# A change to a kernel

A Trainium2 kernel in Tile. Each change is traced through the code before it is run; then its result is given, and at the end why.

## The inputs

From the reference program:

~~~python
D_MODEL = 2048
BATCH = 1
SEQ = 256
DEPTH = 1
DEC_BATCH = 8
DEC_SEQ = 8
PAST_LEN = 2048
PAGE_SIZE = 128
N_HEADS = 4
D_QK = 256
D_V = 512
D_MLSTM = N_HEADS * D_V
D_CONV = D_MODEL
CONV_W = 31
D_FF = 5632
CHUNK = 128
LN_EPS = 1e-5
ALPHA = (2.0 * DEPTH) ** 0.25
BETA = (8.0 * DEPTH) ** -0.25
_SIZES = (N_HEADS * D_QK, N_HEADS * D_QK, D_MLSTM, D_MLSTM, N_HEADS, N_HEADS,
          D_CONV, D_CONV, D_MODEL, D_MODEL)
D_IN = int(sum(_SIZES))
SPLIT_IDX = [int(s) for s in np.cumsum(_SIZES)[:-1]]
kernel_name = "hybrid_mlstm_conformer_decoder_step"
_first_inputs = setup_inputs
_narrow_inputs = setup_inputs
~~~

The reference program's inputs, by name, type and shape:

~~~text
x_prompt: float32 [1, 256, 2048]
x_sample: float32 [8, 8, 2048]
state_C: float32 [1, 8, 4, 256, 512]
state_n: float32 [1, 8, 4, 256]
state_m: float32 [1, 8, 4]
cache_conv: float32 [1, 8, 30, 2048]
ffn1_w1: float32 [1, 2048, 5632]
ffn1_w3: float32 [1, 2048, 5632]
ffn1_w2: float32 [1, 5632, 2048]
ln1_g: float32 [1, 2048]
ln1_b: float32 [1, 2048]
w_in: float32 [1, 2048, 14344]
b_igate: float32 [1, 4]
b_fgate: float32 [1, 4]
mh_norm_g: float32 [1, 2048]
conv_w: float32 [1, 31, 2048]
conv_b: float32 [1, 2048]
conv_ln_g: float32 [1, 2048]
conv_ln_b: float32 [1, 2048]
w_out: float32 [1, 2048, 2048]
ln2_g: float32 [1, 2048]
ln2_b: float32 [1, 2048]
ffn2_w1: float32 [1, 2048, 5632]
ffn2_w3: float32 [1, 2048, 5632]
ffn2_w2: float32 [1, 5632, 2048]
ln3_g: float32 [1, 2048]
ln3_b: float32 [1, 2048]
~~~

## The kernel

This version passes the check below.

~~~python
import collections
import functools
import numpy as np
import concourse.bass as bass
import concourse.tile as tile
from concourse import mybir
F32 = mybir.dt.float32
F32R = mybir.dt.float32r
AF = mybir.ActivationFunctionType
ALU = mybir.AluOpType
P = 128
D = 2048
KD = D // P
DFF = 5632
KF = DFF // P
SEQ = 256
NB = 8
NS = 8
TS = NB * NS
T = SEQ + TS
H = 4
DQK = 256
DV = 512
CW = 31
HIST = CW - 1
EPS = 1e-5
ALPHA = 2.0 ** 0.25
NQ = 4
QH = KF // NQ
CB = 8
PB = 4
SEGW = HIST + NS
Q0, K0, V0, O0, A0, G0, GA0, GB0 = 0, 8, 16, 32, 48, 64, 80, 96
GATE_COL = 2 * H * DQK + 2 * H * DV
def w_in_schedule():
    def qkv(h):
        return ([("q", 2 * h + j) for j in range(2)] + [("k", 2 * h + j) for j in range(2)]
                + [("v", 4 * h + j) for j in range(4)])
    def oga(h):
        return [x for j in range(4) for x in (("o", 4 * h + j), ("ga", 4 * h + j))]
    others = qkv(0) + qkv(1) + oga(0) + qkv(2) + oga(1) + qkv(3)
    groups = [[("a", 0), ("g", 0), ("a", 1), ("g", 1)]]
    steps = range(2, KD)
    done = 0
    for n, i in enumerate(steps):
        groups += [[("a", i)], [("g", i)]]
        upto = len(others) * (n + 1) // len(steps)
        groups += [[x] for x in others[done:upto]]
        done = upto
    tail = oga(2) + [("gb", j) for j in range(KD)] + oga(3)
    return groups + [[x] for x in tail]
W_IN_BASE = {"q": Q0, "k": K0, "v": V0, "o": O0, "a": A0, "g": G0, "ga": GA0, "gb": GB0}
def ffn_schedule():
    out = []
    for q in range(NQ):
        f0 = q * QH
        rest = list(range(f0, f0 + QH))
        if q == 0:
            out.append(("up", q, rest[:2]))
            rest = rest[2:]
        out += [("up", q, [f]) for f in rest]
        out += [("down", q, [m]) for m in range(KD)]
    return out
def w_out_schedule():
    return [[0, 1, 2, 3]] + [[m] for m in range(4, KD)]
def block_order():
    order = []
    def ffn(n):
        for kind, q, ms in ffn_schedule():
            if kind == "up":
                order.extend((f"ffn{n}_w{j}", k, m) for k in range(KD) for m in ms for j in (1, 3))
            else:
                order.extend((f"ffn{n}_w2", k, m) for m in ms for k in range(q * QH, (q + 1) * QH))
    ffn(1)
    for group in w_in_schedule():
        order.extend(("w_in", k, W_IN_BASE[x] + i) for k in range(KD) for x, i in group)
    for ms in w_out_schedule():
        order.extend(("w_out", k, m) for k in range(KD) for m in ms)
    ffn(2)
    return order
PARAMS = ["ln1_g", "ln1_b", "conv_b", "conv_ln_g", "conv_ln_b", "mh_norm_g", "ln2_g", "ln2_b", "ln3_g", "ln3_b"]
ROWS = 32 + H
R_M, R_K, R_E, R_W, R_N = 0, T, 2 * T, 3 * T, 1024
C_ID, C_TRI, C_BTRI, C_PICK, C_GATE, C_SEL = 0, 128, 256, 320, 352, 360
C_N = C_SEL + H * P
class Stream:
    AHEAD = 3
    RAW_AHEAD = 3
    def __init__(self, nc, pool, src, n_blocks):
        self.nc, self.pool, self.src = nc, pool, src
        self.n_chunks, self.n_parts = n_blocks // CB, n_blocks // PB
        self.raw, self.parts = {}, {}
        self.next_raw = self.next_split = 0
        self.i = 0
    def load(self, pieces=1):
        c = self.next_raw
        self.next_raw += 1
        t = self.pool.tile([P, CB * P], F32, tag="wraw", name="wraw", bufs=4)
        n = CB * P // pieces
        for i in range(pieces):
            s = slice(i * n, (i + 1) * n)
            self.nc.sync.dma_start(out=t[:, s], in_=self.src[c][:, s])
            yield
        self.raw[c] = t
    def _split(self, p):
        nc = self.nc
        c, j = divmod(p, CB // PB)
        raw = self.raw[c][:, j * PB * P:(j + 1) * PB * P]
        if (j + 1) * PB == CB:
            del self.raw[c]
        hi = self.pool.tile([P, PB * P], F32R, tag="whi", name="whi", bufs=5)
        lo = self.pool.tile([P, PB * P], F32R, tag="wlo", name="wlo", bufs=5)
        nc.scalar.activation(hi, raw, AF.Copy)
        nc.vector.tensor_tensor(out=lo, in0=raw, in1=hi.bitcast(F32), op=ALU.subtract)
        self.parts[p] = (hi, lo)
    def advance(self, p):
        while self.next_raw < min(p // (CB // PB) + self.RAW_AHEAD + 1, self.n_chunks):
            for _ in self.load():
                pass
        while self.next_split < min(p + self.AHEAD + 1, self.n_parts):
            self._split(self.next_split)
            self.next_split += 1
    def get(self):
        p, j = divmod(self.i, PB)
        if j == 0:
            self.parts.pop(p - 1, None)
            self.advance(p)
        self.i += 1
        hi, lo = self.parts[p]
        s = slice(j * P, (j + 1) * P)
        return hi[:, s], lo[:, s]
class Kernel:
    TICK = 4
    def __init__(self, tc, a):
        self.tc, self.nc, self.a = tc, tc.nc, a
        self.lanes = [collections.deque() for _ in range(4)]
        self.blocks = 0
    def later(self, gen, lane=0):
        self.lanes[lane].append(gen)
    def step(self, lane):
        if lane:
            try:
                next(lane[0])
            except StopIteration:
                lane.popleft()
    def tick(self):
        for lane in self.lanes:
            self.step(lane)
    def drain(self, lanes, done):
        while not done():
            assert any(self.lanes[i] for i in lanes)
            for i in lanes:
                self.step(self.lanes[i])
    def t(self, name, dtype=F32, shape=None):
        return self.tp.tile(shape or [P, T], dtype, tag="t", name=name)
    def acc(self, n=T):
        return self.ps.tile([P, n], F32, tag="acc", name="acc", bufs=5)
    def sm(self, shape, name):
        return self.ps.tile(shape, F32, tag="sm", name=name, bufs=3)
    def mm3(self, ps, block, xh, xl, first, last):
        hi, lo = block
        mm = self.nc.tensor.matmul
        mm(ps, hi, xh, start=first, stop=False)
        mm(ps, hi, xl, start=False, stop=False)
        mm(ps, lo, xh, start=False, stop=last)
    def gemm(self, accs, xs):
        n = len(xs)
        for k, (xh, xl) in enumerate(xs):
            for ps in accs:
                self.mm3(ps, self.stream.get(), xh, xl, k == 0, k == n - 1)
                self.blocks += 1
                if self.blocks % self.TICK == 0:
                    self.tick()
    def col(self, name, k):
        i = PARAMS.index(name) * KD + k
        return self.par[:, i:i + 1]
    def scol(self, name, factor, k):
        return self.scaled[name, factor][:, k:k + 1]
    def rsqrt(self, r, v):
        nc = self.nc
        t = self.t("rsq")
        nc.scalar.activation(t, v, AF.Ln)
        nc.scalar.activation(r, t, AF.Exp, scale=-0.5)
        nc.scalar.activation(t, r, AF.Square)
        nc.vector.tensor_tensor(out=t, in0=t, in1=v, op=ALU.mult)
        return nc.vector.scalar_tensor_tensor(out=r, in0=t, scalar=-3.0, in1=r, op0=ALU.add, op1=ALU.mult)
    def tanh_half(self, x, bias=None):
        t = self.t("th")
        self.nc.scalar.activation(t, x, AF.Tanh, scale=0.5, **({} if bias is None else {"bias": bias}))
        return t
    def sigmoid(self, x, bias=None):
        t = self.tanh_half(x, bias)
        self.nc.vector.tensor_scalar(t, t, 0.5, 0.5, op0=ALU.mult, op1=ALU.add)
        return t
    def preload_log(self):
        self.tc.keep_in_program_order(self.nc.scalar.preload_act_table_set("natural_log_exp_and_others"))
    def split(self, x, names=("xh", "xl")):
        nc = self.nc
        hi, lo = self.t(names[0], F32R), self.t(names[1], F32R)
        nc.scalar.activation(hi, x, AF.Copy)
        nc.vector.tensor_tensor(out=lo, in0=x, in1=hi.bitcast(F32), op=ALU.subtract)
        return hi, lo
    def total(self, ps, n, x, start=True, stop=True):
        for i, part in enumerate(self.split(x)):
            self.nc.tensor.matmul(ps, self.one_r[n], part, start=start and i == 0, stop=stop and i == 1)
    def ahead(self, j, z, name):
        nc = self.nc
        hi, lo = (self.t(x, F32R, [P, T + 2]) for x in ("eh", "el"))
        g = self.col(name + "_g", j)
        nc.scalar.activation(hi[:, :T], z, AF.Copy, scale=g)
        nc.vector.scalar_tensor_tensor(out=lo[:, :T], in0=z, scalar=g, in1=hi[:, :T].bitcast(F32), op0=ALU.mult, op1=ALU.subtract)
        for x, src in zip((hi, lo), self.gb[name]):
            nc.vector.tensor_copy(x[:, T:], src[:, j, :].bitcast(F32))
        return hi, lo
    def normed(self, ps, norm):
        nc = self.nc
        w = self.mp.tile([P, 2], F32, tag="w2", name="w2", bufs=4)
        nc.vector.tensor_copy(w, ps[:, T:])
        t = self.t("late")
        nc.vector.tensor_tensor(out=t, in0=ps[:, :T], in1=norm.r, op=ALU.mult)
        nc.vector.scalar_tensor_tensor(out=t, in0=norm.mr, scalar=w[:, 0:1], in1=t, op0=ALU.mult, op1=ALU.subtract)
        nc.scalar.activation(t, t, AF.Identity, scale=0.5, bias=w[:, 1:2])
        return t
    def first_group(self, count, norm, name):
        accs = [self.acc(T + 2) for _ in range(count)]
        ys = []
        def tiles():
            for k in range(KD):
                ys.append(self.affine_split(*norm.scaled(k, name)))
                norm.z[k] = None
                yield
        self.later(tiles(), 1)
        self.gemm(accs, norm.early)
        self.drain((1,), lambda: len(ys) == KD)
        norm.early.clear()
        return [self.normed(ps, norm) for ps in accs], ys
    def joined(self, x, name):
        t = self.t(name)
        hi, lo = x
        self.nc.gpsimd.tensor_tensor(out=t, in0=hi.bitcast(F32), in1=lo.bitcast(F32), op=ALU.add)
        return t
    def build(self):
        tc, nc, a = self.tc, self.nc, self.a
        with (
            tc.tile_pool(name="const", bufs=1) as cp,
            tc.tile_pool(name="w", bufs=2) as wp,
            tc.tile_pool(name="t", bufs=72) as tp,
            tc.tile_pool(name="m", bufs=2) as mp,
            tc.tile_pool(name="ps", bufs=2, space=bass.MemoryType.PSUM) as ps,
        ):
            self.tp, self.mp, self.ps = tp, mp, ps
            st = self.stream = Stream(nc, wp, a["wst"], len(block_order()))
            xs = []
            def x(n):
                k = len(xs)
                n = min(n, KD - k)
                raw = mp.tile([P, n * T], F32, tag="c0", name="xraw", bufs=3)
                nc.sync.dma_start(out=raw, in_=a["xT"][:, k * T:(k + n) * T])
                xs.extend(self.split(raw[:, i * T:(i + 1) * T]) for i in range(n))
            x(1)
            for _ in st.load(CB // PB):
                x(1)
            while len(xs) < KD:
                if st.next_raw <= st.RAW_AHEAD:
                    for _ in st.load():
                        pass
                x(2 if len(xs) < 7 else 3)
            self.consts(cp)
            norm = self.ffn(1, xs)
            mix, ys = self.mixer(norm)
            norm = self.out_proj(mix, ys)
            self.last_norm(self.ffn(2, None, norm))
    def consts(self, cp):
        nc, a = self.nc, self.a
        cst = cp.tile([P, C_N], F32, name="cst")
        nc.sync.dma_start(out=cst, in_=a["cst"])
        self.ident = cst[:, C_ID:C_ID + P]
        self.tri = cst[:, C_TRI:C_TRI + P]
        self.btri = cst[:TS, C_BTRI:C_BTRI + TS]
        self.pick = cst[:, C_PICK:C_PICK + NB // 2 * NS]
        self.pick_g = cst[:4 * H, C_GATE:C_GATE + 2 * H]
        self.par = cp.tile([P, len(PARAMS) * KD], F32, name="par")
        nc.sync.dma_start(out=self.par, in_=a["par"])
        self.cw = cp.tile([P, KD, CW], F32, name="cw")
        nc.sync.dma_start(out=self.cw, in_=a["cw"])
        self.wg = cp.tile([P, KD, 2 * H], F32, name="wg")
        nc.sync.dma_start(out=self.wg, in_=a["wg"])
        self.gbias = cp.tile([P, 2 * H], F32, name="gbias")
        nc.sync.dma_start(out=self.gbias, in_=a["gbias"].partition_broadcast(P))
        self.n0 = cp.tile([P, H, 2, NB], F32, name="n0")
        nc.sync.dma_start(out=self.n0, in_=a["n0"])
        self.m0 = cp.tile([H, NB], F32, name="m0")
        nc.sync.dma_start(out=self.m0, in_=a["m0"])
        self.nn = cp.tile([P, H, 2, 1 + NB], F32, name="nn")
        self.ones = cp.tile([P, P], F32, name="ones")
        nc.vector.memset(self.ones, 1.0)
        self.mean_d = cp.tile([P, P], F32, name="mean_d")
        nc.vector.memset(self.mean_d, 1.0 / D)
        self.minus_mean = cp.tile([P, P], F32, name="minus_mean")
        nc.vector.memset(self.minus_mean, -1.0 / D)
        self.one_r = {}
        for n in (1, D, D // 2, DV):
            self.one_r[n] = cp.tile([P, P], F32R, name=f"one_{n}")
            nc.vector.tensor_scalar(self.one_r[n], self.ones, 1.0 / n, None, op0=ALU.mult)
        self.gb = {}
        for n in ("ln1", "ln2"):
            i = PARAMS.index(n + "_g")
            src = self.par[:, i * KD:(i + 2) * KD].rearrange("p (c k) -> p k c", c=2)
            hi, lo = (cp.tile([P, KD, 2], F32R, name=f"{n}_{x}") for x in ("hi", "lo"))
            nc.scalar.activation(hi, src, AF.Copy)
            nc.vector.tensor_tensor(out=lo, in0=src, in1=hi.bitcast(F32), op=ALU.subtract)
            self.gb[n] = hi, lo
        self.scaled = {}
        for f, names in (-0.5, [n for n in PARAMS if n.endswith("_g")]), (-0.125, ["mh_norm_g"]), (0.5, ["conv_ln_b"]):
            for n in names:
                if (n, f) not in self.scaled and not (n == "mh_norm_g" and f == -0.5):
                    t = cp.tile([P, KD], F32, name=f"{n}_scaled")
                    i = PARAMS.index(n) * KD
                    nc.vector.tensor_scalar(t, self.par[:, i:i + KD], f, None, op0=ALU.mult)
                    self.scaled[n, f] = t
        self.ident_r = cp.tile([P, P], F32R, name="ident_r")
        nc.vector.tensor_copy(self.ident_r, self.ident)
        self.sel = cp.tile([ROWS, H * P], F32R, name="sel")
        nc.vector.tensor_copy(self.sel, cst[:ROWS, C_SEL:C_SEL + H * P])
    def ffn(self, n, xs, norm=None):
        nc = self.nc
        z = [None] * KD
        hs = {}
        new = Norm(self, z, EPS / ALPHA ** 2, "ln1" if n == 1 else None, KD)
        for kind, q, ms in ffn_schedule():
            if kind == "up":
                if xs is None:
                    accs, xs = self.first_group(2 * len(ms), norm, "ln2")
                else:
                    accs = [self.acc() for _ in range(2 * len(ms))]
                    self.gemm(accs, xs)
                for j, f in enumerate(ms):
                    s = self.t("s")
                    nc.scalar.activation(s, accs[2 * j], AF.Silu)
                    hh = self.t("h")
                    nc.vector.tensor_tensor(out=hh, in0=s, in1=accs[2 * j + 1], op=ALU.mult)
                    hs[f] = self.split(hh, ("hh", "hl"))
                    if f == KF - 1:
                        self.preload_log()
                continue
            m, = ms
            if q == 0:
                z[m] = self.joined(xs[m], "z")
            ps = self.acc()
            self.gemm([ps], [hs[f] for f in range(q * QH, (q + 1) * QH)])
            nc.vector.scalar_tensor_tensor(out=z[m], in0=ps, scalar=0.5 / ALPHA, in1=z[m], op0=ALU.mult, op1=ALU.add)
            if q == NQ - 1:
                if m == 0:
                    xs.clear()
                new.add(m)
            if m == KD - 1:
                for f in range(q * QH, (q + 1) * QH):
                    del hs[f]
        new.finish()
        return new
    def last_norm(self, norm):
        nc = self.nc
        by_pe, by_pool = (0, 4, 8, 12), (3, 7, 11, 15)
        z, d = norm.z, {}
        def centre(k):
            eng = nc.gpsimd if k in by_pool else nc.vector
            eng.tensor_tensor(out=z[k], in0=z[k], in1=norm.mean, op=ALU.subtract)
            d[k] = z[k]
        with self.tc.issue_after(norm.sums.ins):
            for k in by_pe:
                d[k] = self.acc()
                nc.tensor.matmul(d[k], self.ident, z[k], start=True, stop=False)
                nc.tensor.matmul(d[k], self.minus_mean, norm.s, start=False, stop=True)
        for k in (3, 7, 1):
            centre(k)
        with self.tc.issue_after(norm.var.ins):
            for k in (2, 5, 6, 9, 11, 15):
                centre(k)
        first = None
        for k in list(d) + [k for k in range(KD) if k not in d]:
            with self.tc.issue_after((norm.last if k in d else first).ins):
                if k not in d:
                    centre(k)
                eng = nc.gpsimd if k in by_pool else nc.vector
                mul = eng.tensor_tensor(out=z[k], in0=d[k], in1=norm.r, op=ALU.mult)
                if eng is nc.vector and first is None:
                    first = mul
                g, b = self.scol("ln3_g", -0.5, k), self.col("ln3_b", k)
                if k % 3 == 1:
                    nc.vector.tensor_scalar(z[k], z[k], g, b, op0=ALU.mult, op1=ALU.add)
                else:
                    nc.scalar.activation(z[k], z[k], AF.Identity, scale=g, bias=b)
                nc.sync.dma_start(out=self.a["yT"][k], in_=z[k])
    def affine_split(self, u, b):
        nc = self.nc
        hi, lo = self.t("xh", F32R), self.t("xl", F32R)
        nc.scalar.activation(hi, u, AF.Identity, bias=b)
        nc.vector.scalar_tensor_tensor(out=lo, in0=u, scalar=b, in1=hi.bitcast(F32), op0=ALU.add, op1=ALU.subtract)
        return hi, lo
    def gates_product(self, ys):
        nc, mp = self.nc, self.mp
        w = mp.tile([P, KD, 2, 2 * H], F32R, tag="wgp", name="wgp", bufs=1)
        nc.scalar.activation(w[:, :, 0, :], self.wg, AF.Copy)
        nc.vector.tensor_tensor(out=w[:, :, 1, :], in0=self.wg, in1=w[:, :, 0, :].bitcast(F32), op=ALU.subtract)
        g8 = self.acc()[:4 * H, :]
        for k, parts in enumerate(ys):
            for i, x in enumerate(parts):
                nc.tensor.matmul(g8, w[:, k].rearrange("p i h -> p (i h)"), x, start=k + i == 0, stop=k == KD - 1 and i == 1)
        self.later(self.gates(g8))
    def gates(self, g8):
        nc, mp = self.nc, self.mp
        mm = nc.tensor.matmul
        row = lambda name: self.t(name)[:H, :]
        grow = self.t("grow")[:4 * H, :]
        nc.scalar.activation(grow, g8, AF.Copy)
        yield
        tp = self.sm([P, 3, 2 * H], "gt")
        for i, n in enumerate((P, P, TS)):
            mm(tp[:n, i, :], grow[:, i * P:i * P + n], self.pick_g, start=True, stop=True)
        gt = mp.tile([P, 3, 2 * H], F32, tag="gt", name="gt", bufs=1)
        nc.vector.memset(gt, 0.0)
        gb = self.gbias.unsqueeze(1).to_broadcast([P, 3, 2 * H])
        for sl in (np.s_[:, 0:2, :], np.s_[:TS, 2:3, :]):
            nc.vector.tensor_tensor(out=gt[sl], in0=tp[sl], in1=gb[sl], op=ALU.add)
        ig, fg = gt[:, :, 0:H], gt[:, :, H:2 * H]
        sp = mp.tile([P, 3, H], F32, tag="sp", name="sp", bufs=1)
        nc.scalar.activation(sp, fg, AF.Abs)
        nc.scalar.activation(sp, sp, AF.Exp, scale=-1.0)
        nc.scalar.activation(sp, sp, AF.Ln, bias=1.0)
        lf = mp.tile([P, 3, H], F32, tag="lf", name="lf", bufs=1)
        nc.vector.scalar_tensor_tensor(out=lf, in0=fg, scalar=0.0, in1=sp, op0=ALU.min, op1=ALU.subtract)
        yield
        yield
        bp = self.sm([P, 3, H], "bp")
        mm(bp[:, 0, :], self.tri, lf[:, 0, :], start=True, stop=True)
        mm(bp[:, 1, :], self.ones, lf[:, 0, :], start=True, stop=False)
        mm(bp[:, 1, :], self.tri, lf[:, 1, :], start=False, stop=True)
        mm(bp[:TS, 2, :], self.btri, lf[:TS, 2, :], start=True, stop=True)
        b = mp.tile([P, 3, H], F32, tag="b", name="b", bufs=1)
        acol = mp.tile([P, 3, H], F32, tag="acol", name="acol", bufs=1)
        for sl in (np.s_[:, 0:2, :], np.s_[:TS, 2, :]):
            nc.vector.tensor_copy(b[sl], bp[sl])
            nc.vector.tensor_tensor(out=acol[sl], in0=ig[sl], in1=b[sl], op=ALU.subtract)
        yield
        yield
        ap_, bp_ = self.sm([H, T], "arow"), self.sm([H, T], "brow")
        for i, n in enumerate((P, P, TS)):
            nc.tensor.transpose(ap_[:, i * P:i * P + n], acol[:n, i, :], self.ident[:n, :n])
            nc.tensor.transpose(bp_[:, i * P:i * P + n], b[:n, i, :], self.ident[:n, :n])
        arow, brow = row("arow"), row("brow")
        nc.scalar.activation(brow, bp_, AF.Copy)
        nc.vector.tensor_copy(arow, ap_)
        yield
        seg = lambda x: x.rearrange("h (g e) -> h g e", e=NS)
        cur, s = arow, 1
        while s < SEQ:
            new = row("mrow")
            if s < NS:
                nc.vector.tensor_copy(new, cur)
                o3, n3 = seg(cur[:, SEQ:]), seg(new[:, SEQ:])
                nc.vector.tensor_tensor(out=n3[:, :, s:], in0=o3[:, :, s:], in1=o3[:, :, :NS - s], op=ALU.max)
            else:
                nc.vector.tensor_copy(new[:, :s], cur[:, :s])
                nc.vector.tensor_copy(new[:, SEQ:], cur[:, SEQ:])
            nc.vector.tensor_tensor(out=new[:, s:SEQ], in0=cur[:, s:SEQ], in1=cur[:, :SEQ - s], op=ALU.max)
            cur = new
            s *= 2
            yield
        rows = mp.tile([H, R_N], F32, tag="c0", name="rows", bufs=3)
        mrow, wk, em, wr = (rows[:, o:o + n] for o, n in ((R_M, T), (R_K, T), (R_E, T), (R_W, TS)))
        m0b = self.m0.unsqueeze(2).to_broadcast([H, NB, NS])
        nc.vector.tensor_scalar(mrow[:, :SEQ], cur[:, :SEQ], 0.0, None, op0=ALU.max)
        nc.vector.tensor_tensor(out=seg(mrow[:, SEQ:]), in0=seg(cur[:, SEQ:]), in1=m0b, op=ALU.max)
        nc.vector.tensor_scalar(wk[:, :SEQ], arow[:, :SEQ], mrow[:, SEQ - 1:SEQ], None, op0=ALU.subtract)
        last = seg(mrow[:, SEQ:])[:, :, NS - 1:].to_broadcast([H, NB, NS])
        nc.vector.tensor_tensor(out=seg(wk[:, SEQ:]), in0=seg(arow[:, SEQ:]), in1=last, op=ALU.subtract)
        nc.scalar.activation(wk, wk, AF.Exp)
        nc.vector.tensor_tensor(out=em, in0=brow, in1=mrow, op=ALU.add)
        mnew = mp.tile([H, 1 + NB], F32, tag="mnew", name="mnew", bufs=1)
        nc.vector.tensor_copy(mnew[:, 0:1], em[:, SEQ - 1:SEQ])
        nc.vector.tensor_copy(mnew[:, 1:], seg(em[:, SEQ:])[:, :, NS - 1])
        nc.scalar.activation(em, em, AF.Exp, scale=-1.0)
        nc.vector.tensor_tensor(out=seg(wr), in0=m0b, in1=seg(mrow[:, SEQ:]), op=ALU.subtract)
        nc.scalar.activation(wr, wr, AF.Exp)
        yield
        parts = mp.tile([ROWS, R_N], F32R, tag="parts", name="parts", bufs=1)
        nc.vector.memset(parts.bitcast(F32), 0.0)
        nc.scalar.activation(parts[:H], rows, AF.Copy)
        nc.vector.tensor_tensor(out=parts[32:32 + H], in0=rows, in1=parts[:H].bitcast(F32), op=ALU.subtract)
        self.acol, self.rows = acol, parts
        yield
        nc.sync.dma_start(out=self.a["m_new"], in_=mnew)
    def conv(self, i, acc_a, acc_g, done):
        nc, mp, a = self.nc, self.mp, self.a
        pu = mp.tile([P, HIST + SEQ], F32, tag="pu", name="pu", bufs=2)
        nc.gpsimd.memset(pu[:, :HIST], 0.0)
        us = mp.tile([P, NB, SEGW], F32, tag="us", name="us", bufs=2)
        nc.sync.dma_start(out=us[:, :, :HIST], in_=a["cache"][i])
        sg = self.sigmoid(acc_g)
        three = lambda x: x.rearrange("p (g e) -> p g e", e=NS)
        nc.vector.tensor_tensor(out=pu[:, HIST:], in0=sg[:, :SEQ], in1=acc_a[:, :SEQ], op=ALU.mult)
        nc.vector.tensor_tensor(out=us[:, :, HIST:], in0=three(sg[:, SEQ:]), in1=three(acc_a[:, SEQ:]), op=ALU.mult)
        y = self.t("cy")
        srcs = lambda w: (pu[:, w:w + SEQ], us[:, :, w:w + NS])
        outs = lambda x: (x[:, :SEQ], three(x[:, SEQ:]))
        yield
        for out, src in zip(outs(y), srcs(0)):
            nc.scalar.activation(out, src, AF.Identity, scale=self.cw[:, i, 0:1], bias=self.col("conv_b", i))
        yield
        for w in range(1, CW):
            tap = self.cw[:, i, w:w + 1]
            if i % 2:
                x = mp.tile([P, T], F32, tag="tap", name="tap", bufs=2)
                for out, src in zip(outs(x), srcs(w)):
                    nc.scalar.activation(out, src, AF.Copy, scale=tap)
                nc.gpsimd.tensor_tensor(out=y, in0=y, in1=x, op=ALU.add)
            else:
                for out, src in zip(outs(y), srcs(w)):
                    nc.vector.scalar_tensor_tensor(out=out, in0=src, scalar=tap, in1=out, op0=ALU.mult, op1=ALU.add)
            yield
            if w == 3:
                nc.sync.dma_start(out=a["conv_p"][i], in_=pu[:, SEQ:])
                nc.sync.dma_start(out=a["conv_s"][i], in_=us[:, :, NS:])
        done(y)
    def twofold(self, x, inner):
        nc = self.nc
        c = self.mp.tile([P, NB, 2, 2, NS], F32R, tag="cat", name="cat", bufs=3)
        hi, lo = (c[:, :, :, 0, :], c[:, :, :, 1, :]) if inner else (c[:, :, 0, :, :], c[:, :, 1, :, :])
        x4 = x.rearrange("p (g e) -> p g e", e=NS).unsqueeze(2).to_broadcast([P, NB, 2, NS])
        nc.scalar.activation(hi, x4, AF.Copy)
        nc.vector.tensor_tensor(out=lo, in0=x4, in1=hi.bitcast(F32), op=ALU.subtract)
        return c.rearrange("p b i j e -> p (b i j e)")
    def head(self, h, q, k, v):
        nc, mp, a = self.nc, self.mp, self.a
        mm = nc.tensor.matmul
        seg = lambda x: x.rearrange("p (g e) -> p g e", e=NS)
        c0 = {}
        def load(b):
            if b < NB:
                c0[b] = mp.tile([P, 2, DV], F32, tag="c0", name="c0", bufs=3)
                nc.sync.dma_start(out=c0[b], in_=a["C0"][b, h])
        rb = mp.tile([P, R_N], F32, tag="rb", name="rb", bufs=1)
        for c in range(0, R_N, 512):
            pb = self.sm([P, 512], "pb")
            mm(pb, self.sel[:, h * P:(h + 1) * P], self.rows[:, c:c + 512], start=True, stop=True)
            nc.scalar.activation(rb[:, c:c + 512], pb, AF.Copy)
        mb, wk, em, wi = (rb[:, o:o + n] for o, n in ((R_M, T), (R_K, T), (R_E, T), (R_W, TS)))
        wc = seg(wi)[:, :, NS - 1]
        load(0)
        yield
        dt = mp.tile([P, 448], F32, tag="dt", name="dt", bufs=1)
        for c0_, c1, t0, n, i in ((0, 256, 0, P, 0), (256, 384, P, P, 1), (384, 448, SEQ, TS, 2)):
            nc.vector.tensor_scalar(dt[:n, c0_:c1], mb[:n, t0:t0 + c1 - c0_], self.acol[:n, i, h:h + 1], 0.0, op0=ALU.subtract, op1=ALU.max)
        sp = self.sm([P, 448], "sp")
        for c0_, c1, t0, s0, n in ((0, 256, 0, 0, P), (256, 384, P, P, P), (384, 448, SEQ, SEQ, TS)):
            for j in range(2):
                mm(sp[:n, c0_:c1], k[j][:, s0:s0 + n], q[j][:, t0:t0 + c1 - c0_], start=j == 0, stop=j == 1)
        nc.scalar.activation(dt[:, :384], dt[:, :384], AF.Exp, scale=-1.0)
        nc.scalar.activation(dt[:TS, 384:], dt[:TS, 384:], AF.Exp, scale=-1.0)
        yield
        for c0_, n, msk in ((0, P, self.tri), (256, P, self.tri), (384, TS, self.btri)):
            w = msk.shape[1]
            nc.vector.tensor_tensor(out=dt[:n, c0_:c0_ + w], in0=dt[:n, c0_:c0_ + w], in1=msk, op=ALU.mult)
        yield
        pt = mp.tile([P, 448], F32, tag="pt", name="pt", bufs=1)
        nc.vector.tensor_tensor(out=pt[:, :384], in0=dt[:, :384], in1=sp[:, :384], op=ALU.mult)
        nc.vector.tensor_tensor(out=pt[:TS, 384:], in0=dt[:TS, 384:], in1=sp[:TS, 384:], op=ALU.mult)
        ph, pl = (mp.tile([P, 448], F32R, tag=x, name=x, bufs=1) for x in ("ph", "pl"))
        yield
        for n, cs in (P, slice(0, 384)), (TS, slice(384, 448)):
            nc.scalar.activation(ph[:n, cs], pt[:n, cs], AF.Copy)
            nc.vector.tensor_tensor(out=pl[:n, cs], in0=pt[:n, cs], in1=ph[:n, cs].bitcast(F32), op=ALU.subtract)
        kw = [self.t("kw") for _ in range(2)]
        for j in range(2):
            nc.vector.tensor_tensor(out=kw[j], in0=k[j], in1=wk, op=ALU.mult)
        k.clear()
        yield
        for j in range(2):
            nn = self.nn[:, h, j, :]
            nc.vector.tensor_reduce(out=nn[:, 0:1], in_=kw[j][:, :SEQ], axis=mybir.AxisListType.X, op=ALU.add)
            ns = mp.tile([P, NB], F32, tag="ns", name="ns", bufs=2)
            nc.vector.tensor_reduce(out=ns, in_=seg(kw[j][:, SEQ:]), axis=mybir.AxisListType.X, op=ALU.add)
            nc.vector.tensor_tensor(out=nn[:, 1:], in0=self.n0[:, h, j, :], in1=wc, op=ALU.mult)
            nc.vector.tensor_tensor(out=nn[:, 1:], in0=nn[:, 1:], in1=ns, op=ALU.add)
        yield
        vt, kt = [], []
        for i, n in enumerate((P, P, TS)):
            tv = self.sm([P, DV], "tv")
            for j in range(4):
                nc.tensor.transpose(tv[:n, j * P:(j + 1) * P], v[j][:, i * P:i * P + n], self.ident)
            x = [mp.tile([P, DV], F32R, tag=f"v{p}{i}", name="vt", bufs=1) for p in "hl"]
            nc.scalar.activation(x[0][:n], tv[:n], AF.Copy)
            nc.vector.tensor_tensor(out=x[1][:n], in0=tv[:n], in1=x[0][:n].bitcast(F32), op=ALU.subtract)
            vt.append(x)
            yield
        tk = self.sm([P, 2 * DQK], "tk")
        for i in range(2):
            for j in range(2):
                nc.tensor.transpose(tk[:, (2 * i + j) * P:(2 * i + j + 1) * P], kw[j][:, i * P:(i + 1) * P], self.ident)
        kt = [mp.tile([P, 2 * DQK], F32R, tag=f"k{p}", name="kt", bufs=1) for p in "hl"]
        nc.scalar.activation(kt[0], tk, AF.Copy)
        nc.vector.tensor_tensor(out=kt[1], in0=tk, in1=kt[0].bitcast(F32), op=ALU.subtract)
        yield
        qs, qc = [], []
        qn = self.sm([P, T], "qn")
        one = self.one_r[1]
        for x in (ph, pl):
            mm(qn[:, :SEQ], one, x[:, :SEQ], start=x is ph, stop=False)
            mm(qn[:, P:SEQ], one, x[:, 256:384], start=False, stop=x is pl)
        for x in (ph, pl):
            mm(qn[:, SEQ:], one[:TS, :], x[:TS, 384:], start=x is ph, stop=False)
        for j in range(2):
            x = mp.tile([P, TS], F32, tag="qs", name="qs", bufs=2)
            nc.vector.tensor_tensor(out=x, in0=q[j][:, SEQ:], in1=wi, op=ALU.mult)
            qs.append(x)
        q.clear()
        yield
        xs = []
        for j in range(2):
            x = mp.tile([P, NB, NS], F32, tag="qn0", name="qn0", bufs=2)
            nc.vector.tensor_tensor(out=x, in0=seg(qs[j]), in1=self.n0[:, h, j, :].unsqueeze(2).to_broadcast([P, NB, NS]), op=ALU.mult)
            xs.append(x.rearrange("p g e -> p (g e)"))
            qc.append(self.twofold(qs[j], True))
        yield
        for j in range(2):
            mm(qn[:, SEQ:], self.ones, xs[j], start=False, stop=j == 1)
        den = self.t("den")
        nc.scalar.activation(den, qn, AF.Abs)
        nc.vector.tensor_tensor(out=den, in0=den, in1=em, op=ALU.max)
        nc.vector.reciprocal(den, den)
        yield
        cn = mp.tile([P, 2, DV], F32, tag="c0", name="cn", bufs=3)
        for j in range(2):
            js = slice(j * P, (j + 1) * P)
            cp = self.sm([P, DV], "cp")
            for i in range(2):
                block = [x[:, i * DQK + j * P:i * DQK + (j + 1) * P] for x in kt]
                self.mm3(cp, block, *vt[i], i == 0, i == 1)
            nc.scalar.activation(cn[:, j, :], cp, AF.Copy)
            yield
        load(1)
        vs = [self.sm([P, DV], "vs") for _ in range(2)]
        for j in range(4):
            c = self.twofold(v[j][:, SEQ:], True)
            yield
            for g in range(2):
                mm(vs[g][:, j * P:(j + 1) * P], c[:, g * P:(g + 1) * P], self.ident_r, start=True, stop=True)
            if j == 0:
                nc.sync.dma_start(out=a["C_p"][h], in_=cn)
        v.clear()
        vst = [mp.tile([P, DV], F32R, tag=f"vst{g}", name=f"vst{g}", bufs=1) for g in range(2)]
        for g in range(2):
            nc.scalar.activation(vst[g], vs[g], AF.Copy)
        ks = self.sm([P, 2, DQK], "ks")
        for j in range(2):
            c = self.twofold(kw[j][:, SEQ:], False)
            yield
            for g in range(2):
                mm(ks[:, g, j * P:(j + 1) * P], c[:, g * P:(g + 1) * P], self.ident_r, start=True, stop=True)
        del kw
        kst = mp.tile([P, 2, DQK], F32R, tag="kst", name="kst", bufs=1)
        nc.scalar.activation(kst, ks, AF.Copy)
        st = mp.tile([P, 2, DV], F32, tag="st", name="st", bufs=1)
        def halves(b):
            out = []
            for j in range(2):
                hi = mp.tile([P, DV], F32R, tag="chi", name="chi", bufs=2)
                lo = mp.tile([P, DV], F32R, tag="clo", name="clo", bufs=2)
                nc.scalar.activation(hi, c0[b][:, j, :], AF.Copy)
                nc.vector.tensor_tensor(out=lo, in0=c0[b][:, j, :], in1=hi.bitcast(F32), op=ALU.subtract)
                out.append((hi, lo))
            return out
        parts = halves(0)
        yield
        for b in range(NB):
            g, i = divmod(b, NB // 2)
            r = slice(32 * i, 32 * (i + 1))
            bs = slice(32 * b, 32 * (b + 1))
            ip = self.sm([P, DV], "ip")
            for j in range(2):
                for n, x in enumerate(parts[j]):
                    mm(ip[:32, :], qc[j][:, bs], x, start=j == 0 and n == 0, stop=j == 1 and n == 1)
            nc.scalar.activation(st[r, g, :], ip[:32, :], AF.Copy)
            yield
            for j in range(2):
                cp = self.sm([P, DV], "cps")
                mm(cp, kst[r, g, j * P:(j + 1) * P], vst[g][r, :], start=True, stop=True, tile_position=(32 * i, 0))
                nc.vector.scalar_tensor_tensor(out=c0[b][:, j, :], in0=c0[b][:, j, :], scalar=wc[:, b:b + 1], in1=cp, op0=ALU.mult, op1=ALU.add)
            if b + 1 < NB:
                parts = halves(b + 1)
            yield
            nc.sync.dma_start(out=a["C_s"][b, h], in_=c0.pop(b))
            load(b + 2)
            yield
        hv = []
        for i in range(4):
            f = slice(i * P, (i + 1) * P)
            num = self.sm([P, T], "num")
            for c, n, t, cs, first, last in (
                (0, P, slice(0, SEQ), slice(0, SEQ), True, False),
                (1, P, slice(P, SEQ), slice(256, 384), False, True),
                (2, TS, slice(SEQ, T), slice(384, 448), True, False),
            ):
                self.mm3(num[:, t], [x[:n, f] for x in vt[c]], ph[:n, cs], pl[:n, cs], first, last)
            for g in range(2):
                s = slice(SEQ + g * TS // 2, SEQ + (g + 1) * TS // 2)
                mm(num[:, s], st[:, g, f], self.pick, start=False, stop=g == 1)
            x = self.t("hv")
            nc.vector.tensor_tensor(out=x, in0=den, in1=num, op=ALU.mult)
            hv.append(x)
            yield
        def mean(xs):
            s = self.t("s")
            nc.vector.tensor_tensor(out=s, in0=xs[0], in1=xs[1], op=ALU.add)
            for x in xs[2:]:
                nc.vector.tensor_tensor(out=s, in0=s, in1=x, op=ALU.add)
            return s
        s = mean(hv)
        yield
        yield
        mu = self.sm([P, T], "mean")
        self.total(mu, DV, s)
        yield
        sq = []
        for x in hv:
            nc.vector.tensor_tensor(out=x, in0=x, in1=mu, op=ALU.subtract)
            s = self.t("sq")
            nc.scalar.activation(s, x, AF.Square)
            sq.append(s)
        yield
        s = mean(sq)
        yield
        yield
        var = self.sm([P, T], "var")
        self.total(var, DV, s)
        rs, v = self.t("rs"), self.t("v")
        nc.vector.tensor_scalar(v, var, EPS, None, op0=ALU.add)
        self.rsqrt(rs, v)
        self.heads[h] = (hv, rs)
    def mixer(self, before):
        nc = self.nc
        cy = [None] * KD
        self.heads = {}
        norm = Norm(self, cy, EPS)
        parts, pend, so = {}, {}, {}
        mix = [None] * KD
        gated = set()
        ys = None
        def mixed(i):
            if i in so and i in gated:
                x = so.pop(i)
                nc.vector.scalar_tensor_tensor(out=x, in0=cy[i], scalar=0.5, in1=x, op0=ALU.mult, op1=ALU.add)
                cy[i] = None
                mix[i] = self.split(x, ("mh", "ml"))
        def conv_done(i, y):
            cy[i] = y
            norm.add(i)
            if norm.n == KD:
                norm.finish()
                self.later(conv_out(), 1)
        def conv_out():
            for j in range(KD):
                u, b = norm.scaled(j, "conv_ln")
                s = self.sigmoid(u, self.scol("conv_ln_b", 0.5, j))
                nc.vector.scalar_tensor_tensor(out=u, in0=u, scalar=b, in1=s, op0=ALU.add, op1=ALU.mult)
                self.silu_done = j + 1
                yield
        self.silu_done = 0
        for n, group in enumerate(w_in_schedule()):
            if ys is None:
                accs, ys = self.first_group(len(group), before, "ln1")
            else:
                accs = [self.acc() for _ in group]
                self.gemm(accs, ys)
            for (x, i), ps in zip(group, accs):
                if x in "qkv":
                    t = self.t(x)
                    nc.scalar.activation(t, ps, AF.Copy, scale=DQK ** -0.5 if x == "k" else 1.0)
                    h = i // (4 if x == "v" else 2)
                    parts.setdefault((x, h), []).append(t)
                    if x == "v" and i % 4 == 3:
                        self.later(self.head(h, *(parts.pop((y, h)) for y in "qkv")))
                elif x == "a":
                    pend[i] = ps
                elif x == "g":
                    self.later(self.conv(i, pend.pop(i), ps, functools.partial(conv_done, i)), 2 + i % 2)
                    self.step(self.lanes[2 + i % 2])
                elif x == "gb":
                    s = self.tanh_half(ps)
                    self.drain((2, 3, 1), lambda: self.silu_done > i)
                    nc.vector.scalar_tensor_tensor(out=cy[i], in0=s, scalar=1.0, in1=cy[i], op0=ALU.add, op1=ALU.mult)
                    gated.add(i)
                    mixed(i)
                elif x == "o":
                    s = self.tanh_half(ps)
                    self.drain((0,), lambda: i // 4 in self.heads)
                    hv, rs = self.heads[i // 4]
                    hx = hv[i % 4]
                    nc.vector.scalar_tensor_tensor(out=hx, in0=hx, scalar=self.scol("mh_norm_g", -0.125, i), in1=rs, op0=ALU.mult, op1=ALU.mult)
                    nc.vector.scalar_tensor_tensor(out=hx, in0=s, scalar=1.0, in1=hx, op0=ALU.add, op1=ALU.mult)
                else:
                    s = self.tanh_half(ps)
                    hv, _ = self.heads[i // 4]
                    so[i], hv[i % 4] = hv[i % 4], None
                    nc.vector.scalar_tensor_tensor(out=so[i], in0=s, scalar=1.0, in1=so[i], op0=ALU.add, op1=ALU.mult)
                    mixed(i)
            if n == 2:
                self.gates_product(ys)
        return mix, ys
    def out_proj(self, mix, ys):
        nc = self.nc
        nc.sync.dma_start(out=self.a["n_new"], in_=self.nn)
        self.preload_log()
        z = [None] * KD
        norm = Norm(self, z, EPS / ALPHA ** 2, "ln2", 12)
        for m in range(KD):
            z[m] = self.joined(ys[m], "z")
            ys[m] = None
        for ms in w_out_schedule():
            accs = [self.acc() for _ in ms]
            self.gemm(accs, mix)
            for m, ps in zip(ms, accs):
                nc.vector.scalar_tensor_tensor(out=z[m], in0=ps, scalar=1.0 / ALPHA, in1=z[m], op0=ALU.mult, op1=ALU.add)
                norm.add(m)
        mix.clear()
        norm.finish()
        return norm
class Norm:
    HALF = KD // 2
    def __init__(self, k, z, eps, name=None, room=0):
        self.k, self.z, self.nc, self.eps = k, z, k.nc, eps
        self.name, self.room, self.own = name, room, room > 0
        self.s = self.q = self.c = None
        self.early = []
        self.late = False
        self.n, self.done, self.seen = 0, [], set()
    def _add(self, x, y):
        self.nc.vector.tensor_tensor(out=x, in0=x, in1=y, op=ALU.add)
    def _shift(self, j):
        eng = self.nc.gpsimd if self.own else self.nc.vector
        eng.tensor_tensor(out=self.z[j], in0=self.z[j], in1=self.c, op=ALU.subtract)
    def _square(self, z):
        t = self.k.t("sq")
        self.nc.scalar.activation(t, z, AF.Square)
        if self.q is None:
            self.q = t
        else:
            self._add(self.q, t)
    def _ahead(self, upto):
        while self.name and len(self.early) < upto:
            j = len(self.early)
            self.early.append(self.k.ahead(j, self.z[j], self.name))
    def center(self):
        nc, k = self.nc, self.k
        yield
        yield
        p = k.sm([P, T], "c")
        k.total(p, D // 2, self.s)
        c = k.t("nc")
        nc.scalar.activation(c, p, AF.Copy)
        nc.vector.scalar_tensor_tensor(out=self.s, in0=c, scalar=-float(self.HALF), in1=self.s, op0=ALU.mult, op1=ALU.add)
        self.c = c
        if self.own:
            for j in set(range(KD)) - self.seen:
                self._shift(j)
        for n in range(KD):
            if n == len(self.done):
                break
            j = self.done[n]
            self._shift(j)
            if n >= self.HALF:
                self._add(self.s, self.z[j])
            self._square(self.z[j])
            self._ahead(min(n + 1, self.room))
            yield
        self.late = True
    def add(self, m):
        k, z = self.k, self.z
        if self.n == KD - 1:
            k.drain((1,), lambda: self.late)
        self.n += 1
        self.seen.add(m)
        if self.n <= self.HALF:
            if self.n == 1:
                self.s = k.t("ns")
                k.nc.vector.tensor_copy(self.s, z[m])
            else:
                self._add(self.s, z[m])
            self.done.append(m)
            if self.n == self.HALF:
                k.later(self.center(), 1)
        elif self.c is None:
            self.done.append(m)
        else:
            if not self.own:
                self._shift(m)
            self._add(self.s, z[m])
            self._square(z[m])
            if self.late:
                self._ahead(min(self.n, self.room))
    def finish(self):
        nc, k = self.nc, self.k
        ps, pq = k.sm([P, T], "ps"), k.sm([P, T], "pq")
        if self.name or not self.own:
            k.total(ps, D, self.s)
            k.total(pq, D, self.q)
        else:
            nc.tensor.matmul(ps, k.mean_d, self.s, start=True, stop=True)
            self.sums = nc.tensor.matmul(pq, k.mean_d, self.q, start=True, stop=True)
        self._ahead(KD)
        v, self.r, self.mean = k.t("v"), k.t("r"), k.t("mean")
        nc.scalar.activation(v, ps, AF.Square)
        self.var = nc.vector.scalar_tensor_tensor(out=v, in0=pq, scalar=self.eps, in1=v, op0=ALU.add, op1=ALU.subtract)
        nc.scalar.activation(self.mean, ps, AF.Copy)
        self.last = k.rsqrt(self.r, v)
        if self.name:
            self.mr = k.t("mr")
            nc.vector.tensor_tensor(out=self.mr, in0=self.mean, in1=self.r, op=ALU.mult)
    def scaled(self, j, name):
        nc, k, z = self.nc, self.k, self.z[j]
        eng = nc.gpsimd if self.own and j % 4 else nc.vector
        eng.tensor_tensor(out=z, in0=z, in1=self.mean, op=ALU.subtract)
        nc.vector.scalar_tensor_tensor(out=z, in0=z, scalar=k.scol(name + "_g", -0.5, j), in1=self.r, op0=ALU.mult, op1=ALU.mult)
        return z, k.col(name + "_b", j)
def _layout(inputs):
    f = {k: np.asarray(v) for k, v in inputs.items()}
    x = np.concatenate([f["x_prompt"].reshape(SEQ, D), f["x_sample"].reshape(TS, D)], 0)
    w_in = f["w_in"][0]
    g0, g1 = GATE_COL, GATE_COL + 2 * H
    mats = {n: f[n][0] for n in ("ffn1_w1", "ffn1_w3", "ffn1_w2", "ffn2_w1", "ffn2_w3", "ffn2_w2", "w_out")}
    mats["w_in"] = np.concatenate([w_in[:, :g0], w_in[:, g1:]], 1)
    order = block_order()
    wst = np.empty((len(order) // CB, P, CB, P), np.float32)
    for i, (n, k, m) in enumerate(order):
        wst[i // CB, :, i % CB, :] = mats[n][k * P:(k + 1) * P, m * P:(m + 1) * P]
    cst = np.zeros((P, C_N), np.float32)
    cst[:, C_ID:C_ID + P] = np.eye(P)
    cst[:, C_TRI:C_TRI + P] = np.triu(np.ones((P, P)))
    for b in range(NB):
        r = slice(b * NS, (b + 1) * NS)
        cst[r, C_BTRI + b * NS:C_BTRI + (b + 1) * NS] = np.triu(np.ones((NS, NS)))
    for b in range(NB // 2):
        for part in range(2):
            r = 32 * b + part * NS
            cst[r:r + NS, C_PICK + b * NS:C_PICK + (b + 1) * NS] = np.eye(NS)
    for part in range(2):
        cst[part * 2 * H:(part + 1) * 2 * H, C_GATE:C_GATE + 2 * H] = np.eye(2 * H)
    for h in range(H):
        for r in (h, 32 + h):
            cst[r, C_SEL + h * P:C_SEL + (h + 1) * P] = 1.0
    c = np.ascontiguousarray
    return {
        "xT": c(x.T.reshape(KD, P, T).transpose(1, 0, 2)).reshape(P, KD * T),
        "wst": wst.reshape(len(order) // CB, P, CB * P),
        "wg": c(w_in[:, g0:g1].reshape(KD, P, 2 * H).transpose(1, 0, 2)),
        "gbias": c(np.concatenate([f["b_igate"][0], f["b_fgate"][0]])),
        "cst": cst,
        "par": c(np.stack([f[n][0].reshape(KD, P) for n in PARAMS], 0).transpose(2, 0, 1).reshape(P, -1)),
        "cw": c(f["conv_w"][0].reshape(CW, KD, P).transpose(2, 1, 0)),
        "cache": c(f["cache_conv"][0].reshape(NB, HIST, KD, P).transpose(2, 3, 0, 1)),
        "C0": c(f["state_C"][0].reshape(NB, H, 2, P, DV).transpose(0, 1, 3, 2, 4)),
        "n0": c(f["state_n"][0].reshape(NB, H, 2, P).transpose(3, 1, 2, 0)),
        "m0": c(f["state_m"][0].T),
    }
_OUTS = {
    "yT": (KD, P, T),
    "C_p": (H, P, 2, DV), "C_s": (NB, H, P, 2, DV), "n_new": (P, H, 2, 1 + NB), "m_new": (H, 1 + NB),
    "conv_p": (KD, P, HIST), "conv_s": (KD, P, NB, HIST),
}
def kernel(**inputs):
    import concourse.bacc as _bacc
    from concourse.bass_utils import run_bass_kernel_spmd as _run
    nc = _bacc.Bacc("TRN2", target_bir_lowering=False, num_devices=1, dynamic_dma_scratch_size=1024)
    arrays, aps = {}, {}
    for name, x in _layout(inputs).items():
        arrays[f"in_{name}"] = x
        aps[name] = nc.dram_tensor(f"in_{name}", x.shape, mybir.dt.from_np(x.dtype), kind="ExternalInput").ap()
    for name, shape in _OUTS.items():
        aps[name] = nc.dram_tensor(f"out_{name}", shape, F32, kind="ExternalOutput").ap()
    with tile.TileContext(nc, schedule_with_timeline_sim=True) as tc:
        Kernel(tc, aps).build()
    r = _run(nc, [arrays], core_ids=[0])
    o = {n: r.results[0][f"out_{n}"] for n in _OUTS}
    c = np.ascontiguousarray
    y = o["yT"].reshape(D, T).T
    m = o["m_new"]
    n = o["n_new"].transpose(3, 1, 2, 0).reshape(1 + NB, H, DQK)
    return (
        c(y[:SEQ]).reshape(1, SEQ, D),
        c(y[SEQ:]).reshape(NB, NS, D),
        c(o["C_p"].transpose(0, 2, 1, 3)).reshape(1, 1, H, DQK, DV),
        c(n[0]).reshape(1, 1, H, DQK),
        c(m[:, 0]).reshape(1, 1, H),
        c(o["conv_p"].reshape(D, HIST).T).reshape(1, 1, HIST, D),
        c(o["C_s"].transpose(0, 1, 3, 2, 4)).reshape(1, NB, H, DQK, DV),
        c(n[1:]).reshape(1, NB, H, DQK),
        c(m[:, 1:].T).reshape(1, NB, H),
        c(o["conv_s"].reshape(D, NB, HIST).transpose(1, 2, 0)).reshape(1, NB, HIST, D),
    )
~~~

## The check

Each version is built for the chip and then run in the instruction-level simulator with its race detector on. The run must end, and the outputs must be finite and agree with the reference within bounds. A version can fail by a data race, a semaphore race, a deadlock, NaN or inf, wrong values, a read of memory that it has not written, or a refusal by the build. The simulator fills memory that was never written with NaN and refuses most reads of bytes that still belong to an earlier tile. Tile gives a tile its slot at its first write; tiles of one tag take their slots in the order in which the code first writes them, while other ready work may be reordered; a deadlock over slots is found when the kernel is built.

## Change 1, to the kernel above

~~~diff
--- before.py
+++ after.py
@@ -25,8 +25,9 @@
 HIST = CW - 1
 EPS = 1e-5
 ALPHA = 2.0 ** 0.25
-NQ = 4
-QH = KF // NQ
+QS = [4] * 11
+NQ = len(QS)
+Q_AT = [sum(QS[:i]) for i in range(NQ + 1)]
 CB = 8
 PB = 4
 SEGW = HIST + NS
@@ -53,8 +54,7 @@
 def ffn_schedule():
     out = []
     for q in range(NQ):
-        f0 = q * QH
-        rest = list(range(f0, f0 + QH))
+        rest = list(range(Q_AT[q], Q_AT[q + 1]))
         if q == 0:
             out.append(("up", q, rest[:2]))
             rest = rest[2:]
@@ -70,7 +70,7 @@
             if kind == "up":
                 order.extend((f"ffn{n}_w{j}", k, m) for k in range(KD) for m in ms for j in (1, 3))
             else:
-                order.extend((f"ffn{n}_w2", k, m) for m in ms for k in range(q * QH, (q + 1) * QH))
+                order.extend((f"ffn{n}_w2", k, m) for m in ms for k in range(Q_AT[q], Q_AT[q + 1]))
     ffn(1)
     for group in w_in_schedule():
         order.extend(("w_in", k, W_IN_BASE[x] + i) for k in range(KD) for x, i in group)
@@ -244,7 +244,7 @@
         with (
             tc.tile_pool(name="const", bufs=1) as cp,
             tc.tile_pool(name="w", bufs=2) as wp,
-            tc.tile_pool(name="t", bufs=72) as tp,
+            tc.tile_pool(name="t", bufs=58) as tp,
             tc.tile_pool(name="m", bufs=2) as mp,
             tc.tile_pool(name="ps", bufs=2, space=bass.MemoryType.PSUM) as ps,
         ):
@@ -347,14 +347,14 @@
             if q == 0:
                 z[m] = self.joined(xs[m], "z")
             ps = self.acc()
-            self.gemm([ps], [hs[f] for f in range(q * QH, (q + 1) * QH)])
+            self.gemm([ps], [hs[f] for f in range(Q_AT[q], Q_AT[q + 1])])
             nc.vector.scalar_tensor_tensor(out=z[m], in0=ps, scalar=0.5 / ALPHA, in1=z[m], op0=ALU.mult, op1=ALU.add)
             if q == NQ - 1:
                 if m == 0:
                     xs.clear()
                 new.add(m)
             if m == KD - 1:
-                for f in range(q * QH, (q + 1) * QH):
+                for f in range(Q_AT[q], Q_AT[q + 1]):
                     del hs[f]
         new.finish()
         return new
~~~

### Trace

1. The hunks, in the diff's order.
- `NQ = 4`, `QH = KF // NQ` become `QS = [4] * 11`, `NQ = 11` and `Q_AT = [0, 4, ..., 44]`: host-side indices only.
- `ffn_schedule` takes its hidden blocks from `range(Q_AT[q], Q_AT[q + 1])`.
- `block_order` takes the `w2` rows of the weight stream from the same ranges.
- The pool `t` goes from `bufs=72` to `bufs=58`. It holds every tile made by `self.t`, all of tag "t", for the whole kernel.
- `ffn` uses the new ranges for the down gemm's operands and for `del hs[f]`.

2. Indices. `sum(QS) = 44 = KF`, so `Q_AT[11] = 44`. At q=0, `rest` is [0,1,2,3]; the pair [0,1] goes first, then [2] and [3]. At q=5 it is 20..23, and at q=10 it is 40..43. Every hidden block is made once and read in the down pass of its own group. `if f == KF - 1` is still met, at f=43. No name `QH` remains in the printed code. This closes.

3. Weight stream. Does the layout match the order of `get()`? For an up group, `gemm` loops k, then accumulators in the order w1, w3 for each f; `block_order` emits k, then m, then j in (1, 3). For a down group, `gemm([ps], [hs[f] ...])` asks for k in `Q_AT[q]..Q_AT[q+1]` for one m; `block_order` emits `for m in ms for k in range(...)`. The total of w2 blocks is 11 * 16 * 4 = 704 = 16 * 44, as before. The total stays a multiple of CB, since each matrix contributes a multiple of 16 blocks. This closes.

4. Accumulation into z. `z[m] = self.joined(xs[m], "z")` runs at q=0, and each of the 11 groups adds `0.5 / ALPHA * ps`. The sum over groups equals the full product. Each gemm has `k == 0` as its start and `k == n - 1` as its stop, with n=4, so each accumulator is a complete group in its own PSUM tile. This closes.

5. Ticks. A down gemm now has 4 blocks, so it gives about one tick instead of nearly three. Does `Norm.center` still finish? It is queued by `add(7)`. The gemms of m=8 and m=9 pass its two bare yields, while `add(8)` and `add(9)` take the branch `elif self.c is None` and append to `done`. In the gemm of m=10 the body sets `self.c` and shifts z for j outside `seen` = {0..9}, so 10..15; those tiles exist since q=0, and the later addition of ps commutes with the shift. `add(10)` and on take the last branch and add to `s` and `q`. `add(15)` calls `k.drain((1,), lambda: self.late)`, and lane 1 holds the generator, so the assertion holds. Entries 8 and 9 are added by `if n >= self.HALF`. Nothing is counted twice.

6. Slots inside the feed-forward part. Live tiles of tag "t" are 32 of `xs`, 16 of z and 8 of `hs`, making 56; `s` and `hh` add 2, giving 58. The old figures were 32 + 16 + 22 + 2 = 72. The new count was evidently formed from this part alone. In the last group `xs` has its last reads in the up gemms, so 32 slots come back before the `early` tiles (up to 32) are made: 16 + 32 plus `s`, `q`, `c` and a square fits when the hidden tiles have drained. After `add(15)` all reads of `hs` precede the last `early` pairs in the code, so they can be released. This part closes.

7. Slots in the mixer. Which tiles of the same tag live together there? `first_group` builds `ys` through `affine_split`, which calls `self.t("xh", F32R)` and `self.t("xl", F32R)`: 16 pairs, 32 tiles. `self.gemm(accs, ys)` reads all of them for every later w_in group, up to the last, ("ga", 15). After that `out_proj` reads them once more in `z[m] = self.joined(ys[m], "z")`. No `ys` tile can be released before that read.

8. The products of the mixer are `mix[i] = self.split(x, ("mh", "ml"))`, again two tiles of tag "t" per i, 32 in all. Their last reader is `self.gemm(accs, mix)` in `out_proj`. The schedule's tail is `oga(2)`, then gb 0..15, then `oga(3)`. So pairs 0..11 are made as gb 0..11 pass, which is 24 tiles, and pairs 12..15 are made in `oga(3)` as each ga arrives.

9. Could anything free a slot in time? By the first write of the 27th `mix` tile (i=13), 32 of `ys` and 26 of `mix` already fill 58 slots. Besides them, `cy[14..15]`, the remaining `hv` tiles and the `rs` of head 3 are live, so the stop comes earlier still. Around gb 11 there are already 32 + 24 + `cy[12..15]` = 60, before the head tiles.

10. Could reordering help? A `ys` slot needs its `joined` read to run. That instruction writes a new "z" tile of tag "t", whose first write comes after every `mix` first write in the code, and Tile keeps that order within a tag. A `mix` slot needs the out-projection gemm, which sums over all 16 k and waits for the missing pairs; it cannot finish with any `mix` tile unwritten. Neither group can yield a slot. With 72 slots, 64 plus a few fitted; with 58 they cannot, on any schedule. Python's `ys[m] = None` and `mix.clear()` do not alter this, as the accesses themselves stand after the blocked write.

11. Other places. The pool shrinks by 14 slots, so SBUF space is not at risk. No instruction changes its operands, engine or dtype, so no new hardware rule is in play, and no synchronisation is written by hand.

12. Weighing. Indices, stream order, accumulation and ticks all hold. The slot count fails with certainty: `ys` and `mix` alone need 64 slots of tag "t" at once against 58, and every holder waits for a later write of the same tag. The forecast is a deadlock over slots, found when the kernel is built.

Verdict before the run: it deadlocks (chance of passing: 3 in 100).

### Result

The version deadlocked.

~~~text
DeadlockException: Deadlock detected!
Tile cat_17057 (needed by I-17058, InstActivation from kernel.py::530) is waiting for a slot of tag 'cat' (without tag= or offset=, a tile's tag is its name) of pool 'm' (bufs=3); all of that tag's slots are held by cat_16898, cat_16903, cat_17018.
Tile v_16433 (needed by I-16434, InstActivation from kernel.py::778) is waiting for a slot of tag 't' of pool 't' (bufs=58); all of that tag's slots are held by cy_10642, cy_10652, cy_11536, cy_11546, cy_12375, cy_12613, cy_13364, cy_14003, cy_14630, cy_15390, cy_15889, cy_16341, hv_13579, hv_13615, hv_13653, hv_13685, hv_15220, hv_15256, hv_15295, hv_15331, k_15708, k_15983, nc_15097, ns_11508, sq_15101, v_16176, xh_10261, xh_10283, xh_10307, xh_10329, xh_10353, xh_10375, xh_10399, xh_10421, xh_10445, xh_10467, xh_10491, xh_10513, xh_10537, xh_10559, xh_10583, xh_10605, xl_10262, xl_10284, xl [cut]
Tile acc_16910 (needed by I-16917, InstMatmult from kernel.py::163) is waiting for a slot of tag 'acc' (without tag= or offset=, a tile's tag is its name) of pool 'ps' (bufs=5); all of that tag's slots are held by acc_16342, acc_16435, acc_16532, acc_16662, acc_16786.
Tile wraw_17093 (needed by I-17094, InstDMACopy from kernel.py::102) is waiting for a slot of tag 'wraw' (without tag= or offset=, a tile's tag is its name) of pool 'w' (bufs=4); all of that tag's slots are held by wraw_16847, wraw_16911, wraw_16968, wraw_17036.
Tile whi_16970 (needed by I-16972, InstActivation from kernel.py::113) is waiting for a slot of tag 'whi' (without tag= or offset=, a tile's tag is its name) of pool 'w' (bufs=5); all of that tag's slots are held by whi_16818, whi_16849, whi_16880, whi_16913, whi_16939.
Tile pu_18340 (needed by I-18341, InstMemset from kernel.py::496) is waiting for a slot of tag 'pu' (without tag= or offset=, a tile's tag is its name) of pool 'm' (bufs=2); all of that tag's slots are held by pu_17025, pu_17622.
[cut]
~~~

## Trying a fix

Steps 7 and 9 found it, though the stop precedes any `mix` tile: `v_16433` waits on tag 't' with `bufs=58`, held by twelve `cy`, eight `hv`, sixteen `xh` and others; the list is cut within `xl`. `bufs=58` counted only `ffn`; the mixer needs its former 72.

~~~diff
--- before.py
+++ after.py
@@ -245,5 +245,5 @@
             tc.tile_pool(name="const", bufs=1) as cp,
             tc.tile_pool(name="w", bufs=2) as wp,
-            tc.tile_pool(name="t", bufs=58) as tp,
+            tc.tile_pool(name="t", bufs=72) as tp,
             tc.tile_pool(name="m", bufs=2) as mp,
             tc.tile_pool(name="ps", bufs=2, space=bass.MemoryType.PSUM) as ps,
~~~

The mixer's code is that of the passing version, and 72 slots carried it there. The groups of four hidden blocks need at most as many slots in `ffn` as groups of eleven did, and the SBUF total returns to a known fit. The remaining risk is the new tick rhythm around `Norm.center` in the last group, where one step comes per down gemm; `add(15)` drains what is left, so a second fault is unlikely. Chance of passing: 93 in 100.

The patched version passed the check.

The patched version passes in the simulator, so the feed-forward part in groups of four and the mixer fit together in 72 slots; it was not run on a chip. The patch cures the fault. It gives up the part of the change that cut the pool by 14 slots; the finer groups stay. No size between 58 and 72 was tried, so "the mixer needs its former 72" says more than the runs show: 58 slots are too few and 72 are enough. That `bufs=58` "counted only `ffn`" is an inference from step 6's sum.

## Why change 1 failed

A slot of a tag comes back only after the last access of its tile, and the tag's first writes keep code order, as the check states. The mixer's tiles outlive many later first writes: `ys` is read up to `joined` in `out_proj`, and the conv outputs wait for `norm.finish()`. Before the change, 72 slots left room for these lifetimes.

On a chip. The build stops while the instructions are being ordered, so no program exists and nothing reaches a chip.

The trace in hindsight. The outcome and the starved tag were right; steps 7 and 10 hold as the ground of the forecast. The place was late. Step 9 names the stretch "Around gb 11", though it allows that the stop comes earlier; in the run the pool is already full while q/k/v tiles are being written, before any `mix` tile. Step 12's 64 against 58 is a sound bound, but a later one. Step 6's 32 + 16 + 8 + 2 = 58 and 32 + 16 + 22 + 2 = 72 recount correctly; that the new size was "evidently formed from this part alone" is a guess. The patched version keeps the new groups and passes, which agrees with steps 2 to 5.

To carry over. When a pool shared by all phases is cut to suit one phase, count the tiles of that tag live at once in every other phase, including those whose last reader comes much later in the code.
